# A change to a kernel

A Trainium2 kernel in raw Bass. Each change is traced through the code before it is run; then its result is given, and at the end why.

## The inputs

From the reference program:

~~~python
D_MODEL = 1024
BATCH = 1
SEQ = 1024
DEPTH = 1
DEC_BATCH = 8
DEC_SEQ = 4
PAST_LEN = 512
PAGE_SIZE = 128
HEAD_DIM = 64
MIX_W = D_MODEL
RW_W = MIX_W // 2
ATT_W = MIX_W - RW_W
RW_HEADS = RW_W // HEAD_DIM
ATT_HEADS = ATT_W // HEAD_DIM
IDX_HEADS = 4
IDX_DIM = 64
MAX_TOPK = 256
Q_BLOCK = 128
W_LORA = 64
A_LORA = 64
G_LORA = 128
GN_EPS = 64e-5
LN_EPS = 1e-5
D_FF = 11 * D_MODEL // 4
CONV_W = 3
NUM_BUCKETS = 32
MAX_DISTANCE = 128
DEEPNORM_ALPHA = (2 * DEPTH) ** 0.25
DEEPNORM_BETA = (8 * DEPTH) ** -0.25
SHIFT_COLS = 3 * RW_W + W_LORA + A_LORA + G_LORA
ATT_COLS = 3 * ATT_W + IDX_HEADS * IDX_DIM + IDX_DIM + IDX_HEADS
IN_COLS = SHIFT_COLS + ATT_COLS
kernel_name = 'rwkv7_dsa_hybrid_step'
~~~

The reference program's inputs, by name, type and shape:

~~~text
x_prompt: float32 [1, 1024, 1024]
x_sample: float32 [8, 4, 1024]
cache_k: float32 [1, 40, 128, 8, 64]
cache_v: float32 [1, 40, 128, 8, 64]
cache_kidx: float32 [1, 40, 128, 64]
page_table: int32 [8, 4]
state_wkv: float32 [1, 8, 8, 64, 64]
state_shift: float32 [1, 8, 1, 1792]
state_conv: float32 [1, 8, 2, 2816]
rel_bias: float32 [32, 8]
w_in: float32 [1, 1024, 3652]
shift_mu: float32 [1, 1792]
rw_w0: float32 [1, 512]
rw_w_up: float32 [1, 64, 512]
rw_a0: float32 [1, 512]
rw_a_up: float32 [1, 64, 512]
rw_g_up: float32 [1, 128, 512]
rw_k_k: float32 [1, 512]
rw_k_a: float32 [1, 512]
rw_r_k: float32 [1, 8, 64]
rw_gn_g: float32 [1, 512]
rw_gn_b: float32 [1, 512]
w_out: float32 [1, 1024, 1024]
ln1_g: float32 [1, 1024]
ln1_b: float32 [1, 1024]
ffn_w_up: float32 [1, 1024, 5632]
ffn_conv_w: float32 [1, 3, 2816]
ffn_conv_b: float32 [1, 2816]
ffn_w_down: float32 [1, 2816, 1024]
ln2_g: float32 [1, 1024]
ln2_b: float32 [1, 1024]
~~~

## The kernel

This version passes the check below. Parts that the changes do not touch are left out, as marked.

~~~python
import math
from contextlib import ExitStack
import numpy as np
import concourse.bass as bass
from concourse import mybir
F32 = mybir.dt.float32
F16 = mybir.dt.float16
I32 = mybir.dt.int32
U32 = mybir.dt.uint32
ALU = mybir.AluOpType
ACT = mybir.ActivationFunctionType
AX = mybir.AxisListType
P = 128
DM = 1024
T = 1024
NB, NT = 8, 4
NS = NB * NT
TOK = T + NS
KT = DM // P
D = 64
H = 8
# ... lines 22 to 33 left out
NBUCKET = 32
BIG = 1.0e30
CH3 = TOK // 3
SLAB = 256
XS, WSC = 16.0, 256.0
UN = 1.0 / (XS * WSC)
# ... lines 40 to 45 left out
MX0 = XT0 + KT * TOK
WR0 = MX0 + KT * TOK
NRING, NSTAGE = 4, 2
SW = KT * SLAB
# ... lines 50 to 62 left out
        self.names, self.by, self.nth = {}, [], []
# ... lines 64 to 114 left out
    def token_rows(slab, by, first=1, ahead=None):
# ... lines 116 to 284 left out
def t5_bucket(dist):
# ... lines 286 to 288 left out
    return np.where(n < 16, n, np.minimum(large, NBUCKET - 1))
def constants():
    r = np.arange(P)
# ... lines 292 to 301 left out
    c["sels"] = (r[:, None] // IH == np.arange(NS)[None, :]).astype(f)
    c["hirep"] = np.zeros((P, P), f)
    c["hirep"][:32] = (np.arange(P)[None, :] % 32 == np.arange(32)[:, None])
# ... lines 305 to 310 left out
    c["sum4"] = (r[:, None] % NS == np.arange(NS)[None, :]).astype(f)
# ... lines 312 to 314 left out
for _name, _a in CONSTS.items():
    CONST_AT[_name] = (N_CONST, _a.shape[1])
    N_CONST += _a.shape[1]
N_PAR = 42 + 4 * FT + RWT * NB + FT * NB * 2
def rconstants():
    r = np.arange(P)
    f = np.float32
    j, t = r[:, None] % C, np.arange(C)[None, :]
    before, upto = j < t, j <= t
# ... lines 324 to 328 left out
    c["eye2"] = (r[:, None] % D == np.arange(D)[None, :]).astype(f)
    c["cen"] = (np.eye(P) - (r[:, None] // D == r[None, :] // D) / D).astype(f)
    j, t = r[:, None] % NS, np.arange(NS)[None, :]
# ... lines 332 to 335 left out
    c["bsel"] = (j // NT == np.arange(NB)[None, :]).astype(f)
# ... lines 337 to 339 left out
for _name, _a in RCONSTS.items():
    RCONST_AT[_name] = (N_RCONST, _a.shape[1])
    N_RCONST += _a.shape[1]
def step_kernel(nc, i, o):
    ctx = ExitStack()
    with ctx:
        arena = ctx.enter_context(nc.sbuf_tensor("arena", [P, END], F32))
        banks = [ctx.enter_context(nc.psum_tensor(f"bank{n}", [P, 512], F32)) for n in range(8)]
        def sem(name):
            return ctx.enter_context(nc.semaphore(name))
        def words(at, *shape):
            n = int(np.prod(shape))
            a = arena[:, at:at + n]
            if len(shape) == 2:
                return a.rearrange("p (a b) -> p a b", b=shape[1])
            if len(shape) == 3:
                return a.rearrange("p (a b c) -> p a b c", b=shape[1], c=shape[2])
            if len(shape) == 4:
                return a.rearrange("p (a b c d) -> p a b c d", b=shape[1], c=shape[2], d=shape[3])
            return a
        def halves(at, *shape):
            n = int(np.prod(shape))
            a = arena[:, at:at + n // 2].bitcast(F16)
            if len(shape) == 2:
                return a.rearrange("p (a b) -> p a b", b=shape[1])
            return a
        XH, XL = halves(XT0, KT, TOK), halves(XT0 + KT * TOK // 2, KT, TOK)
        half = KT // 2 * TOK
        MXH = [halves(MX0 + q * half, KT // 2, TOK) for q in range(2)]
        MXL = [halves(MX0 + q * half + half // 2, KT // 2, TOK) for q in range(2)]
        WH = [halves(WR0 + s * SW, KT, SLAB) for s in range(NRING)]
        WL = [halves(WR0 + s * SW + SW // 2, KT, SLAB) for s in range(NRING)]
        STG = [words(WS0 + s * SW, KT * SLAB) for s in range(NSTAGE)]
# ... lines 373 to 376 left out
        def const(*shape):
            at = cursor[0]
            cursor[0] += int(np.prod(shape))
            assert cursor[0] <= G0
            return words(at, *shape)
        CON = const(N_CONST)
        def con(name, *shape):
            at, n = CONST_AT[name]
            a = CON[:, at:at + n]
            if len(shape) == 2:
                return a.rearrange("p (a b) -> p a b", b=shape[1])
# ... lines 388 to 399 left out
        RB = const(2, H)
# ... lines 401 to 410 left out
        RWST = words(IX0 + NIX, 4, CH3)
        SIX = words(IX0 + NIX + 4 * CH3, LS)
        ATS = IX0 + NIX + 4 * CH3 + LS
# ... lines 414 to 417 left out
        QI = words(MX0 + half, 2, TOK)
        KI = words(MX0 + half + 2 * TOK, TOK)
        WIT = words(MX0 + half + 3 * TOK, TOK)
        XF = words(G0, KT, TOK)
        OHT = words(G0 + KT * TOK, 3 * P)
        OHS = words(G0 + KT * TOK + 3 * P, NT, LS)
        RBI = words(G0 + KT * TOK + 3 * P + NT * LS, NT, H * NT)
        RBW = words(G0 + KT * TOK + 3 * P + NT * LS + NT * H * NT, H, P)
        BST = words(IX0, H, 3 * P)
        assert H * 3 * P <= NIX and KT * TOK + 3 * P + NT * LS + NT * H * NT + H * P <= IX0 - G0
        KIP = words(G0 + HP * TOK, NB // 2, PAST)
        QIB = words(G0 + HP * TOK + NB // 2 * PAST, NB // 2, 2 * NT * IH)
        SRL = words(G0 + HP * TOK + NB // 2 * PAST + P, LS)
        PTB = arena[0:1, ATS + 768:ATS + 768 + NB * PG].bitcast(I32)
        PB = words(XT0, 2, 2, T)
        PT = words(XT0 + 4 * T, 2, T)
        MB = words(ATS + 800, 2, 2, 2 * P)
        RSB, RBS, OS = (words(ATS + 800 + 8 * P + 2 * P * k, 2, P) for k in range(3))
        assert ATS + 800 + 14 * P <= END
        MXC = words(ATS, H * TQ, 4)
        NMX = words(ATS + 4 * H * TQ, H * TQ)
        SUM = words(ATS + 5 * H * TQ, H * TQ)
        PARTV = words(ATS, SLAB)
        SKB = [words(WR0 + q * SW, PG, HP, P) for q in range(4)]
        SVB = [words(WR0 + q * SW, PG, H * D) for q in range(4)]
        SP = words(WS0, 2, LS)
        SPT = words(WS0 + 2 * LS, 5, P)
        QBD = words(WS0 + 2 * LS + 5 * P, NB, HP, H * NT)
        AOS = words(WS0 + 2 * LS + 5 * P + NB * HP * H * NT, HP, NS)
# ... lines 447 to 454 stand in the diff
        filled = sem("filled")
        freed = {"act": sem("freed_by_act"), "dve": sem("freed_by_dve")}
        dve_chain, act_chain, pool_chain = sem("dve_chain"), sem("act_chain"), sem("pool_chain")
        tables_ready = sem("tables_ready")
        index_read = sem("index_read")
        kip_in = sem("kip_in")
        kit_out, v_out = sem("kit_out"), sem("v_out")
        pt_in = sem("pt_in")
        qib_ready = sem("qib_ready")
        srl_weighted = sem("srl_weighted")
        bias_out, bias_in = sem("bias_out"), sem("bias_in")
        wis_out, wis_in = sem("wis_out"), sem("wis_in")
        rwst_out = [sem(f"rwst_out{q}") for q in range(4)]
        outs_done = sem("outs_done")
        mask_ready = sem("mask_ready")
        mb_ready, mb_used = sem("mb_ready"), sem("mb_used")
        probs_ready = sem("probs_ready")
        negmax_ready, rsum_ready = sem("negmax_ready"), sem("rsum_ready")
        rsum_spread, heads_hi, heads_lo = sem("rsum_spread"), sem("heads_hi"), sem("heads_lo")
        qbd_ready = sem("qbd_ready")
# ... lines 475 to 513 left out
        def bc(a, n):
            return a.unsqueeze(1).broadcast_to([a.shape[0], n, a.shape[1]])
        def bcl(a, n):
            return a.unsqueeze(2).broadcast_to([a.shape[0], a.shape[1], n])
        def sample_attention_tensor(pe, mm, kind, g):
# ... lines 519 to 543 left out
            def values(g):
# ... lines 545 to 551 left out
                for q in range(4):
                    s = slice(32 * q, 32 * q + 32)
# ... lines 554 to 572 left out
        def sample_attention_scalar(act, kind, g):
# ... lines 574 to 589 left out
            if kind == "sheads":
                b = wait_job(act, ("sat", g))
                for h in range(H):
                    s = slice(D * (h % 2), D * (h % 2) + D)
# ... lines 594 to 596 left out
                if g == 1:
                    emptied(act, ("sat", 1))
                    act.activation(MXH[1][:, :, T:TOK], AOS, ACT.Copy, scale=XS).then_inc(aos_hi, 1)
        def sample_attention_vector(dve, link, kind, g):
# ... lines 601 to 612 left out
            if kind == "sheads" and g == 1:
                dve.wait_ge(aos_hi, 1)
                dve.scalar_tensor_tensor(MXL[1][:, :, T:TOK], AOS, XS, MXH[1][:, :, T:TOK], ALU.mult,
                                         ALU.subtract).then_inc(aos_lo, 1)
        def sample_queries(dve, link):
            dve.wait_ge(slab_lo, SL_OUT)
            link(dve.memset(QBD, 0.0))
            for hp in range(HP):
                for s2 in range(2):
                    s, h = slice(D * s2, D * s2 + D), 2 * hp + s2
# ... lines 623 to 634 left out
        def region(*shape):
            at = cursor[0]
            cursor[0] += int(np.prod(shape))
            return words(at, *shape)
# ... lines 639 to 654 left out
        assert 7680 + HT + HT // 2 <= KT * TOK
        WAUP = words(MX0 + half - 2 * TOK // 2, H * D)
# ... lines 657 to 700 left out
        def rcon(name, *shape):
            at, n = RCONST_AT[name]
            a = RC[:, at:at + n]
            return a.rearrange("p (a b) -> p a b", b=shape[1]) if len(shape) == 2 else a
        MSM, ML, M0T, EYE2 = rcon("msm"), rcon("ml", 5, C), rcon("m0t"), rcon("eye2")
        CEN, ZMSK, ZAM, EYE32, BSEL = (rcon(n) for n in ("cen", "zmsk", "zam", "eye32", "bsel"))
        BOTH = (slice(0, D), slice(D, P))
# ... lines 708 to 770 left out
        def rw_tensor(pe, mm, out_halves):
            low = {"zw": (BOTH[0], 0, WAUP), "za": (BOTH[1], 0, WAUP), "zg": (slice(0, P), 1, GUP)}
# ... lines 773 to 800 left out
            def score_products(i, bp):
                bs = [open_bank(pe, ("sm", i, bp, h)) for h in range(2)]
                for k in range(2):
                    for m in range(2):
                        t = slice(P * (2 * bp + k) + C * m, P * (2 * bp + k) + C * m + C)
# ... lines 806 to 811 left out
            def am(i):
                bs = [open_bank(pe, ("am", i, h)) for h in range(2)]
                for k in range(4):
                    for m in range(2):
                        t = slice(P * k + C * m, P * k + C * m + C)
# ... lines 817 to 944 left out
            def out(_, t):
                out_halves(SL_OUT, range(4, KT), (t,))
            rows_of = lambda h4: slice(NS * h4, NS * h4 + NS)
# ... lines 948 to 1088 left out
        def rw_scalar(act, link, split):
# ... lines 1090 to 1111 left out
            def gate(i):
                c = slice(i // 2, i // 2 + 1)
# ... lines 1114 to 1177 left out
            def fo(i, n):
# ... lines 1179 to 1181 left out
                act.activation(MXH[0][:, i // 2, HT * (i % 2):HT * (i % 2) + HT], NORM[i][4], ACT.Copy, scale=XS).then_inc(fo_hi, 1)
# ... lines 1183 to 1238 left out
            def zfo(_):
                act.wait_ge(zfo_ready, 1)
                act.activation(MXH[0][:, :, T:TOK], ZFO, ACT.Copy, scale=XS).then_inc(zfo_hi, 1)
# ... lines 1242 to 1249 left out
        def rw_vector(dve, link):
# ... lines 1251 to 1289 left out
            def km(i):
                c = slice(i // 2, i // 2 + 1)
# ... lines 1292 to 1327 left out
            def xi(i):
# ... lines 1329 to 1333 left out
                dve.tensor_tensor(x, bc(EYE2, 8), x, ALU.subtract).then_inc(xi_ready, 1)
            def level_update(i, l):
# ... lines 1336 to 1338 left out
                for e in range(2):
# ... lines 1340 to 1342 left out
                    dve.tensor_tensor(own, own, new, ALU.subtract).then_inc(freed["dve"], 1)
# ... lines 1344 to 1378 left out
            def fo(i, n):
                c = slice(i // 2, i // 2 + 1)
# ... lines 1381 to 1389 left out
            def mxl(i):
                t = slice(HT * (i % 2), HT * (i % 2) + HT)
# ... lines 1392 to 1394 left out
                link(dve.scalar_tensor_tensor(MXL[0][:, i // 2, t], NORM[i][4], XS, MXH[0][:, i // 2, t], ALU.mult, ALU.subtract))
# ... lines 1396 to 1398 left out
            def zshift(_):
# ... lines 1400 to 1405 left out
                link(dve.tensor_tensor(ZP, ZP, ZR, ALU.subtract))
# ... lines 1407 to 1413 left out
            def zscan(_):
                dve.wait_ge(zg_ready, 1)
                link(dve.tensor_tensor_scan(flat(ZLL), ZRES, flat(ZA[:, 0:4]), 0.0, ALU.mult, ALU.add))
                dve.tensor_tensor(ZE3, ZLL, ZA[:, 0:4], ALU.subtract).then_inc(zll_ready, 1)
# ... lines 1418 to 1439 left out
            def zsm(_):
# ... lines 1441 to 1446 left out
                dve.tensor_tensor(ZIN, bc(EYE32, 2), ZSM[:, :, 0, :], ALU.subtract).then_inc(zin_ready, 1)
# ... lines 1448 to 1460 left out
            def zy(_):
# ... lines 1462 to 1467 left out
                dve.sem_inc(zy_ready, 1)
# ... lines 1469 to 1483 left out
            def zmxl(_):
                dve.wait_ge(zfo_ready, 1)
                dve.wait_ge(zfo_hi, 1)
                dve.scalar_tensor_tensor(MXL[0][:, :, T:TOK], ZFO, XS, MXH[0][:, :, T:TOK], ALU.mult, ALU.subtract).then_inc(z_done, 1)
# ... lines 1488 to 1524 left out
        PARTO = words(G0 + (TQ + 3) * DM, 2, SLAB)
# ... lines 1526 to 1529 left out
        SIL = words(UP0 + 3 * UPW, UPW)
        HF = words(UP0 + 4 * UPW, 2, TOK)
# ... lines 1532 to 1536 left out
        PARTD = words(UP0 + 3 * DM, 2, SLAB)
        assert (TQ + 3) * DM + 2 * SLAB <= UP0 - G0 and 3 * DM + 2 * SLAB <= END - UP0
# ... lines 1539 to 1553 left out
        def late_sync(sp, load_slab):
# ... lines 1555 to 1558 left out
            sp.dma_start(LN1P.rearrange("p a b -> p (a b)"), i["ln1"].broadcast_to([P, 2 * DM])).then_inc(ln1_in, 16)
# ... lines 1560 to 1576 left out
            sp.dma_start(LN2P.rearrange("p a b -> p (a b)"), i["ln2"].broadcast_to([P, 2 * DM])).then_inc(ln2_in, 16)
# ... lines 1578 to 1583 left out
        def late_tensor(pe, mm, rows, cols, sample_part, sample_sum, token_rows, out_halves):
# ... lines 1585 to 1623 left out
            def down(n, g, t):
# ... lines 1625 to 1629 left out
                out = b[:, SLAB * odd:SLAB * odd + SLAB]
                for k in range(kn):
                    hi, lo = HH[f0 + k][:, P * t:P * t + P], HL[f0 + k][:, P * t:P * t + P]
                    for m, (a, x) in enumerate(((hi, WH[r]), (hi, WL[r]), (lo, WH[r]))):
# ... lines 1634 to 1638 left out
            def down_part(n, g):
# ... lines 1640 to 1642 left out
                for k in range(kn):
                    hi, lo = HH[f0 + k][:, T:TOK], HL[f0 + k][:, T:TOK]
                    for m, (a, x) in enumerate(((hi, WH[r]), (hi, WL[r]), (lo, WH[r]))):
                        i = 3 * (f0 + k) + m
                        s = slice(NS * (i % 4), NS * (i % 4) + NS)
                        last = mm(b[s, 0:SLAB], a, x[:, k, :], i < 4, i >= 3 * FT - 4)
                if g == last_g:
                    last.then_inc(filled, 1)
            def down_sum(n):
                emptied(pe, ("dp", n))
                b = open_bank(pe, ("dn", n, TQ))
                mm(b[0:NS, 0:SLAB], SUM4, PARTD[:, n % 2, :], True, True).then_inc(filled, 1)
            for n in range(3):
                for g, kn in enumerate(DN_G):
                    pe.wait_ge(slab_lo, SL_DN + len(DN_G) * n + g + 1)
# ... lines 1658 to 1664 left out
            pe.wait_ge(slab_lo, NSLAB)
# ... lines 1666 to 1673 left out
        def late_scalar(act, link, split):
            for w in (SL_OUT + 2, SL_OUT + 3, SL_UP, SL_UP + 1):
                split(w)
            for kind, t in ln1_order():
                if kind == "part":
                    continue
                if kind == "up":
                    f, n = t
                    b = wait_job(act, ("col", SL_UP + f, 0, n))
                    act.activation(UPB[:, f % 2, 2 + CH3 * n:2 + CH3 * n + CH3], b[:, 0:CH3], ACT.Copy, scale=UN).then_inc(freed["act"], 1)
# ... lines 1684 to 1689 left out
                for q in range(2):
                    b = wait_job(act, ("t1", t, q))
                    act.activation(XH[:, 4 * q:4 * q + 4, P * t:P * t + tn],
                                   b.rearrange("p (k t) -> p k t", k=4)[:, :, 0:tn], ACT.Copy, scale=XS).then_inc(x1_hi, 1)
            split(SL_UP + 2)
            split(SL_UP + 3)
            for f in range(FT):
# ... lines 1697 to 1701 left out
                for n in range(2 if f < UP_EARLY else 0, 3):
                    b = wait_job(act, ("col", w, 0, n))
                    if n < 2:
                        act.activation(u[:, 2 + CH3 * n:2 + CH3 * n + CH3], b[:, 0:CH3], ACT.Copy,
                                       scale=UN).then_inc(freed["act"], 1)
                    else:
                        act.activation(u[:, 2 + 2 * CH3:2 + T], b[:, 0:T - 2 * CH3], ACT.Copy, scale=UN)
                        act.activation(sampled_up(u, 2, NT), b[:, T - 2 * CH3:CH3].rearrange("p (b t) -> p b t", t=NT),
# ... lines 1710 to 1717 left out
                act.activation(HH[f], HF[:, f % 2, :], ACT.Copy, scale=XS).then_inc(hh_ready, 1)
# ... lines 1719 to 1725 left out
        def layer_norm(dve, link, x, done, par):
            tn = x.shape[0]
# ... lines 1728 to 1731 left out
            link(dve.scalar_tensor_tensor(x, x, LNS[0:tn, 12:13], par[0:tn, 0, :], ALU.subtract, ALU.mult))
# ... lines 1733 to 1735 left out
        def late_vector(dve, link):
            dve.wait_ge(resid_in, 16)
            def residual(n, t):
                tn = P if t < TQ else NS
                b = wait_job(dve, ("row", SL_OUT + n, t))
                x = X1[0:tn, t, SLAB * n:SLAB * n + SLAB]
                dve.scalar_tensor_tensor(x, b[0:tn, 0:SLAB], UN / ALPHA, x, ALU.mult, ALU.add).then_inc(freed["dve"], 1)
            def part(n):
# ... lines 1744 to 1746 left out
                dve.tensor_copy(PARTO[:, n % 2, :], b[:, 0:SLAB]).then_inc(freed["dve"], 1)
# ... lines 1748 to 1755 left out
            for kind, t in ln1_order():
# ... lines 1757 to 1769 left out
                for q in range(2):
                    b = wait_job(dve, ("t1", t, q))
                    dve.wait_ge(x1_hi, 2 * t + q + 1)
                    s = (slice(None), slice(4 * q, 4 * q + 4), slice(P * t, P * t + tn))
                    dve.scalar_tensor_tensor(XL[s], b.rearrange("p (k t) -> p k t", k=4)[:, :, 0:tn], XS, XH[s],
                                             ALU.mult, ALU.subtract).then_inc(freed["dve"], 1)
            link(dve.memset(UPB[:, :, 0:2], 0.0))
            for f in range(FT):
# ... lines 1778 to 1792 left out
                for n in range(3):
                    b = wait_job(dve, ("col", w, 1, n))
                    c0 = CH3 * n
                    cn = CH3 if n < 2 else T - 2 * CH3
                    ins = dve.scalar_tensor_tensor(HF[:, f % 2, c0:c0 + cn], b[:, 0:cn], UN, SIL[:, c0:c0 + cn], ALU.mult, ALU.mult)
                    if n == 2:
                        ins = dve.scalar_tensor_tensor(HF[:, f % 2, T:TOK].rearrange("p (b t) -> p b t", t=NT),
                                                       b[:, cn:CH3].rearrange("p (b t) -> p b t", t=NT), UN,
                                                       sampled_up_shifted(SIL), ALU.mult, ALU.mult)
                    ins.then_inc(freed["dve"], 1)
# ... lines 1803 to 1805 left out
                dve.scalar_tensor_tensor(HL[f], HF[:, f % 2, :], XS, HH[f], ALU.mult, ALU.subtract).then_inc(hl_ready, 1)
            dve.wait_ge(resid_in, 16 * 5)
            dve.wait_ge(ln2_in, 16)
            for n in range(4):
                c = slice(SLAB * n, SLAB * n + SLAB)
# ... lines 1811 to 1813 left out
                dve.tensor_copy(PARTD[:, n % 2, :], b[:, 0:SLAB]).then_inc(freed["dve"], 1)
                for i, t in enumerate((0, TQ, *range(1, TQ // 2)) if n < 3 else DOWN_TILES):
                    b = wait_job(dve, ("dn", n, t))
                    if t == TQ:
                        x, src = Y2S[0:NS, c], b[0:NS, 0:SLAB]
                    elif n < 3:
                        x, src = Y2[:, 2 * t:2 * t + 2, c], b.rearrange("p (t n) -> p t n", t=2)
                    else:
                        x, src = Y2[:, t, c], b[:, 0:SLAB]
# ... lines 1823 to 1846 left out
        def stages_tensor(pe, mm, rows, cols, sample_part, sample_sum, token_rows, qk, transposes, values):
            def out_halves(w, ks, ts):
                r = w % NRING
                if ks[0] == 4:
                    pe.wait_ge(heads_lo, len(UNITS))
                    pe.wait_ge(aos_lo, 1)
                    pe.wait_ge(slab_lo, w + 1)
                for t in ts:
                    tn = P if t < TQ else NS
                    b = open_bank(pe, ("row", w, t)) if ks[0] == 4 else bank(("row", w, t))
                    for k in ks:
                        hi, lo = MXH[k // 4][:, k % 4, P * t:P * t + tn], MXL[k // 4][:, k % 4, P * t:P * t + tn]
                        for m, (a, x) in enumerate(((hi, WH[r]), (hi, WL[r]), (lo, WH[r]))):
                            last = mm(b[0:tn, 0:SLAB], a, x[:, k, :], k == 4 and m == 0, k == 3 and m == 2)
# ... lines 1861 to 1877 left out
        def stages_vector(dve, rw, link):
            for step in rw_order():
                rw(*step)
            dve.sem_inc(mx_ready, 1)
            late_vector(dve, link)
        def stages_gpsimd(pool, split, pages):
            rw = rw_gpsimd(pool, split)
            for step in rw_order():
                rw(*step)
            late_gpsimd(pool, split)
        block = ctx.enter_context(nc.Block())
        IJ = [(j, k0, min(512, P * (j + 1) - k0)) for j, k0 in INDEX_BLOCKS]
        def parts(j):
            w = P * (j + 1)
            near = min(2 * P, w)
            out = [(w - near, near, 0, 0)]
            if w > near:
                first = min(w - near, 2 * P)
                out.append((0, first, 0, 2 * P))
                if w - near > first:
                    out.append((first, w - near - first, 1, 0))
            return out
        @block.sync
        def _(sp):
            def load_slab(w):
                if w >= NSTAGE:
# ... lines 1904 to 1915 stand in the diff
            sp.dma_start(PTB, i["page_table"]).then_inc(pt_in, 16)
            sp.dma_start(OHS[0:NBUCKET], i["ohs"]).then_inc(tables_in, 16)
            load_slab(2)
            emptied(sp, ("bias", H - 1))
            sp.dma_start(biasd, BST.rearrange("p a b -> p (a b)")).then_inc(bias_out, 16)
            sp.wait_ge(bias_out, 16)
            skew = bass.AP(biasd.tensor, biasd.offset + P - 1, [[3 * P * H - 1, P], [3 * P, H], [1, 2 * P]])
            sp.dma_start(BIAS, skew).then_inc(bias_in, 16)
            load_slab(3)
            emptied(sp, ("col", SL_KI, 0, 2))
            sp.dma_start(o["kit"], KI[0:D, :]).then_inc(kit_out, 16)
            for w in range(4, SL_RW + 5):
                if w == SL_RW + 1:
                    emptied(sp, ("row", SL_V + 1, TQ - 1))
                    sp.dma_start(o["v"][0:T].rearrange("(t p) n -> p t n", p=P), VT[:, 0:TQ, :]).then_inc(v_out, 16)
                    sp.dma_start(o["v"][T:TOK], VT[0:NS, TQ, :]).then_inc(v_out, 16)
                load_slab(w)
            rw_n = 0
            for w in range(SL_RW, SL_RW + 7):
                if w + 5 < SL_OUT:
                    load_slab(w + 5)
                for m in range(2):
                    for n in range(3):
                        emptied(sp, ("col", w, m, n))
                        sp.dma_start(prw[2 * (w - SL_RW) + m, :, CH3 * n:CH3 * n + CH3],
# ... lines 1941 to 1958 left out
        def _(pe):
            def mm(out, lhsT, rhs, start, stop):
                return nc.tensor.matmul(out, lhsT, rhs, start=start, stop=stop, skip_group_check=True)
            def bias(h):
                b = open_bank(pe, ("bias", h))
                g = slice(NBUCKET * (h % 4), NBUCKET * (h % 4) + NBUCKET)
                mm(b[:, 0:3 * P], RBW[g, h, :], OHT[g, :], True, True).then_inc(filled, 1)
            def sbias(k):
                k0, kn = ((0, PAST), (PAST, NS))[k]
                b = open_bank(pe, ("sbias", k))
                for q in range(NT):
                    last = mm(b[0:H * NT, 0:kn], RBI[0:NBUCKET, q, :], OHS[0:NBUCKET, q, k0:k0 + kn], q == 0, q == NT - 1)
# ... lines 1971 to 1979 left out
            def cols(w, ms=(0, 1), ns=range(3)):
                pe.wait_ge(slab_lo, w + 1)
                r = w % NRING
                for m in ms:
                    for n in ns:
                        b = open_bank(pe, ("col", w, m, n))
                        last = three(b[:, 0:CH3], [(WH[r][:, k, P * m:P * m + P], WL[r][:, k, P * m:P * m + P],
                                                    XH[:, k, CH3 * n:CH3 * n + CH3], XL[:, k, CH3 * n:CH3 * n + CH3])
                                                   for k in range(KT)], CH3)
                        last.then_inc(filled, 1)
            def rows(w, lo, hi, c0=0, cn=SLAB, ts=range(TQ + 1)):
                pe.wait_ge(slab_lo, w + 1)
                r = w % NRING
                for t in ts:
                    tn = P if t < TQ else NS
                    b = open_bank(pe, ("row", w, t))
                    last = three(b[0:tn, 0:cn], [(hi(k)[:, P * t:P * t + tn], lo(k)[:, P * t:P * t + tn],
                                                  WH[r][:, k, c0:c0 + cn], WL[r][:, k, c0:c0 + cn])
                                                 for k in range(KT)], cn)
                    last.then_inc(filled, 1)
            def sample_part(w, lo, hi):
                pe.wait_ge(slab_lo, w + 1)
                r = w % NRING
                b = open_bank(pe, ("part", w))
                for k in range(KT):
                    h, l = hi(k)[:, T:TOK], lo(k)[:, T:TOK]
                    for m, (a, x) in enumerate(((h, WH[r]), (h, WL[r]), (l, WH[r]))):
                        n = 3 * k + m
                        g = slice(NS * (n % 4), NS * (n % 4) + NS)
                        last = mm(b[g, 0:SLAB], a, x[:, k, :], n < 4, n >= 3 * KT - 4)
                last.then_inc(filled, 1)
            def sample_sum(w, part):
                emptied(pe, ("part", w))
                b = open_bank(pe, ("row", w, TQ))
                mm(b[0:NS, 0:SLAB], SUM4, part, True, True).then_inc(filled, 1)
            def token_rows(w, lo, hi, part, first=1):
                sample_part(w, lo, hi)
                rows(w, lo, hi, ts=(first,))
                sample_sum(w, part)
# ... lines 2019 to 2038 stand in the diff
            first_cols(SL_QI)
            pe.wait_ge(slab_lo, SL_KI + 1)
            for n in range(3):
                b = open_bank(pe, ("col", SL_KI, 0, n))
                kw = lambda a, k: a[SL_KI % NRING][:, k, D:D + P]
                three(b[:, 0:CH3], [(kw(WH, k), kw(WL, k), XH[:, k, CH3 * n:CH3 * n + CH3], XL[:, k, CH3 * n:CH3 * n + CH3])
                                    for k in range(KT)], CH3).then_inc(filled, 1)
            def index_weights():
                b = open_bank(pe, ("wi", 0))
                for t in range(TQ + 1):
                    tn = P if t < TQ else NS
                    last = nc.tensor.transpose(b[0:tn, IH * t:IH * t + IH], WIT[D:D + IH, P * t:P * t + tn], IDN[D:D + IH, D:D + IH])
                last.then_inc(filled, 1)
            pe.wait_ge(consts_in, 32)
            emptied(pe, ("col", SL_KI, 0, 2))
            for n, (j, k0, kn) in enumerate(IJ):
                for h in range(IH):
                    b = open_bank(pe, ("index", j, k0, h))
                    s = slice(D * (h % 2), D * (h % 2) + D)
                    mm(b[:, 0:kn], QI[s, h // 2, P * j:P * j + P], KI[s, k0:k0 + kn], True, True).then_inc(filled, 1)
                    if (n, h) == WI_STEP:
                        index_weights()
                if n == 2:
                    pe.wait_ge(tables_in, 16)
# ... lines 2063 to 2083 left out
            def qk(u):
# ... lines 2085 to 2089 left out
                for n, (k0, kn, q, c) in enumerate(ps):
                    for h in (2 * hp, 2 * hp + 1):
                        s = slice(D * (h % 2), D * (h % 2) + D)
# ... lines 2093 to 2105 left out
            def values(u):
# ... lines 2107 to 2113 left out
                for k in range(j + 1):
                    for h2 in range(2):
                        c = slice(D * (2 * hp + h2), D * (2 * hp + h2) + D)
# ... lines 2117 to 2122 left out
        def _(act):
            chain = [0]
            def link(ins):
                chain[0] += 1
                ins.then_inc(act_chain, 1)
# ... lines 2128 to 2130 left out
                b = wait_job(act, ("sbias", k))
                act.activation(SBIAS[0:H * NT, k0:k0 + kn], b[0:H * NT, 0:kn], ACT.Copy).then_inc(freed["act"], 1)
            def split(w):
                s, r = w % NSTAGE, w % NRING
                act.wait_ge(slab_in[s], 16 * (w // NSTAGE + 1))
                if w >= NRING:
                    slab_free(act, w - NRING)
                act.activation(WH[r].rearrange("p a b -> p (a b)"), STG[s], ACT.Copy, scale=WSC).then_inc(slab_hi, 1)
                act.activation(STG[s], STG[s], ACT.Copy, scale=WSC).then_inc(slab_scaled, 1)
            rw_n = [0]
            def cols(w, dst, ms=(0, 1)):
                for m in ms:
                    for n in range(3):
                        b = wait_job(act, ("col", w, m, n))
                        if dst is None:
                            k = rw_n[0]
                            if k >= 4:
                                act.wait_ge(rwst_out[k % 4], 16 * (k // 4))
                            d = RWST[:, k % 4, :]
                            rw_n[0] += 1
# ... lines 2151 to 2160 stand in the diff
            for n in range(3):
                s = slice(CH3 * n, CH3 * n + CH3)
                b = wait_job(act, ("col", SL_KI, 0, n))
# ... lines 2164 to 2170 stand in the diff
                    b = wait_job(act, ("index", j, k0, h))
                    if n >= 3:
                        act.wait_ge(index_read, n - 2)
                    act.activation(RL[:, n % 3, 0:kn], b[:, 0:kn], ACT.Relu, scale=D ** -0.5).then_inc(freed["act"], 1)
                    n += 1
                    if (nb, h) == WI_STEP:
                        b = wait_job(act, ("wi", 0))
                        act.activation(WI[0:NS, TQ, :], b[0:NS, IH * TQ:IH * (TQ + 1)], ACT.Copy)
                        act.activation(WI[:, 0:TQ, :], b[:, 0:IH * TQ].rearrange("p (t h) -> p t h", h=IH), ACT.Copy).then_inc(freed["act"], 1)
                if nb in BIAS_STEPS:
                    sbias(BIAS_STEPS[nb][1])
            for k, (k0, kn) in enumerate(((0, PAST), (PAST, NS))):
                b = wait_job(act, ("sindex", k))
                act.activation(SRL[:, k0:k0 + kn], b[:, 0:kn], ACT.Relu, scale=D ** -0.5).then_inc(freed["act"], 1)
            for w in (SL_V, SL_V + 1):
                for t in (0, "part", 1, TQ, *range(2, TQ)):
                    if w == SL_V and t == "part":
                        split(3)
                    if w == SL_V and t == 2:
                        split(4)
                    if t == "part":
# ... lines 2192 to 2194 left out
                        act.activation(PARTV, b[:, 0:SLAB], ACT.Copy).then_inc(freed["act"], 1)
# ... lines 2196 to 2198 left out
                    act.activation(VT[0:tn, t, SLAB * (w - SL_V):SLAB * (w - SL_V) + SLAB], b[0:tn, 0:SLAB], ACT.Copy,
# ... lines 2200 to 2215 left out
            for kind, u in att_order():
# ... lines 2217 to 2228 left out
                if kind == "ex":
                    j, hp = UNITS[u]
                    for h2 in range(2):
                        n = 2 * u + h2
                        act.wait_ge(negmax_ready, u + 1)
                        act.activation(PB[:, u % 2, h2, 0:P * (j + 1)], PB[:, u % 2, h2, 0:P * (j + 1)], ACT.Exp, scale=-1.0,
                                       bias=NMX[:, n:n + 1], accum_out=SUM[:, n:n + 1]).then_inc(probs_ready, 1)
                if kind == "av":
                    j, hp = UNITS[u]
                    b = wait_job(act, ("av", j, hp))
                    act.activation(RBS[:, u % 2, :], b[:, P:2 * P], ACT.Copy).then_inc(rsum_spread, 1)
                if kind == "mx":
                    j, hp = UNITS[u]
                    emptied(act, ("av", j, hp))
                    act.activation(MXH[1][:, hp, P * j:P * j + P], OS[:, u % 2, :], ACT.Copy, scale=XS).then_inc(heads_hi, 1)
            stages_scalar(act, rw, link, split)
        @block.vector
        def _(dve):
            chain = [0]
            def link(ins):
# ... lines 2249 to 2265 stand in the diff
            for q in range(NT):
                last = dve.tensor_copy(RBI[0:NBUCKET, q, q:H * NT:NT], RBR[0:NBUCKET, :])
            last.then_inc(tables_ready, 1)
            emptied(dve, ("col", SL_QI, 1, 2))
            link(dve.memset(QIB, 0.0))
            for s2 in range(2):
                for h in range(IH):
                    src = QI[D * (h % 2):D * (h % 2) + D, h // 2, T:TOK].rearrange("p (g s t) -> p g s t", s=2, t=NT)
                    dst = QIB[D * s2:D * s2 + D, :, :].rearrange("p g (s t h) -> p g s t h", s=2, t=NT)
                    dve.tensor_copy(dst[:, :, s2, :, h], src[:, :, s2, :]).then_inc(qib_ready, 1)
            emptied(dve, ("wi", 0))
            dve.wait_ge(bias_out, 16)
            n = 0
            for (j, k0, kn) in IJ:
                for h in range(IH):
                    emptied(dve, ("index", j, k0, h))
                    d = IX[:, off(j) + k0:off(j) + k0 + kn]
                    src, wt = RL[:, n % 3, 0:kn], WI[:, j, h:h + 1]
                    if h == 0:
                        ins = dve.tensor_scalar(d, src, wt, None, ALU.mult)
                    else:
                        ins = dve.scalar_tensor_tensor(d, src, wt, d, ALU.mult, ALU.add)
                    ins.then_inc(index_read, 1)
# ... lines 2289 to 2309 left out
            def select(tiles):
# ... lines 2311 to 2333 left out
                for bit in range(31):
                    link(dve.tensor_tensor(cand_i, cur_i, BITC.bitcast(I32).broadcast_to([P, n]), ALU.bitwise_or))
# ... lines 2336 to 2346 left out
                for k, (a, w, _, _) in enumerate(tiles):
# ... lines 2348 to 2353 left out
                    link(dve.tensor_scalar(a, eq, 1.0, BIG, ALU.subtract, ALU.mult))
                dve.sem_inc(mask_ready, 2)
            JUNK = arena[:, MX0 + half:MX0 + half + off(TQ) // 2].bitcast(mybir.dt.bfloat16)
            RWTMP = words(MX0 + half + 2112, 2 * T)
# ... lines 2358 to 2363 left out
            for kind, u in att_order():
# ... lines 2365 to 2368 left out
                if kind == "lg":
# ... lines 2370 to 2374 left out
                    for qq in range(ps[-1][2] + 1):
                        for h2 in range(2):
                            r = 2 * u + h2
                            b = wait_job(dve, ("lg", j, 2 * hp + h2, qq))
                            for n, (k0, kn, q, c) in enumerate(ps):
                                if q == qq:
                                    m = MB[:, u % 2, h2, 0:kn] if n == 0 else IX[:, off(j) + k0:off(j) + k0 + kn]
                                    ins = dve.tensor_tensor_reduce(
                                        PB[:, u % 2, h2, k0:k0 + kn], b[:, c:c + kn], m, -(D ** -0.5), 3.0e38,
                                        ALU.add, ALU.min, MXC[:, r, n:n + 1])
                            ins.then_inc(freed["dve"], 1)
# ... lines 2386 to 2398 left out
                                b = wait_job(dve, ("pt", j, 2 * hp + h2, q))
                                dve.tensor_copy(PT[:, h2, 512 * q:512 * q + P * len(bs)], b[:, 0:P * len(bs)]).then_inc(freed["dve"], 1)
                if kind == "av":
                    j, hp = UNITS[u]
                    dve.wait_ge(rsum_spread, u + 1)
                    if u >= 2:
                        dve.wait_ge(heads_lo, u - 1)
                    b = wait_job(dve, ("av", j, hp))
                    dve.tensor_tensor(OS[:, u % 2, :], b[:, 0:P], RBS[:, u % 2, :], ALU.mult).then_inc(freed["dve"], 1)
                if kind == "mx":
                    j, hp = UNITS[u]
                    dve.wait_ge(heads_hi, u + 1)
                    dve.scalar_tensor_tensor(MXL[1][:, hp, P * j:P * j + P], OS[:, u % 2, :], XS, MXH[1][:, hp, P * j:P * j + P],
                                             ALU.mult, ALU.subtract).then_inc(heads_lo, 1)
            stages_vector(dve, rw, link)
        @block.gpsimd
        def _(pool):
            pages = lambda b, g: pool.value_load(PTB[0:1, PG * b + g:PG * b + g + 1], min_val=0, max_val=NPOOL - 1)
            def split(w):
                s, r = w % NSTAGE, w % NRING
# ... lines 2419 to 2428 stand in the diff
                        split(2)
                    pool.dma_start(KIP[D * (b % 2):D * (b % 2) + D, b // 2, P * g:P * g + P],
                                   i["kidx"][bass.ds(pages(b, g), 1), :, :].rearrange("a d s -> (a d) s")
                                   ).then_inc(kip_in, 16)
            emptied(pool, ("wi", 0))
            pool.dma_start(wis, WI[0:NS, TQ, :]).then_inc(wis_out, 16)
            pool.wait_ge(wis_out, 16)
            pool.dma_start(WIS, wis.rearrange("s (h a) -> (s h) a", a=1)).then_inc(wis_in, 16)
            for w in range(3, SL_OUT):
                split(w)
            pool.wait_ge(mask_ready, 1)
            pool.wait_ge(bias_in, 16)
            for u, (j, hp) in enumerate(UNITS):
                if u >= 2:
                    jj, hh = UNITS[u - 2]
                    emptied(pool, ("lg", jj, 2 * hh + 1, 0))
                near = min(2, j + 1) * P
                pool.tensor_tensor(MB[:, u % 2, :, 0:near], bc(IX[:, off(j + 1) - near:off(j + 1)], 2),
                                   BIAS[:, 2 * hp:2 * hp + 2, 2 * P - near:2 * P], ALU.add).then_inc(mb_ready, 1)
            stages_gpsimd(pool, split, pages)
def one_hot(dist):
    b = t5_bucket(dist)
    return np.stack([((b == n) & (dist >= 0)) for n in range(NBUCKET)]).astype(np.float32)
def lay_out(v):
# ... lines 2453 to 2455 left out
    slab = lambda m: m.reshape(-1, P, m.shape[1]).transpose(1, 0, 2)
# ... lines 2457 to 2461 left out
    slabs = np.zeros((NSLAB, P, KT, SLAB), np.float32)
# ... lines 2463 to 2467 left out
    for n in range(2):
        for s, c0 in ((SL_V, v0), (SL_Q, q0), (SL_K, k0)):
            slabs[s + n] = slab(w_in[:, c0 + SLAB * n:c0 + SLAB * n + SLAB])
    for n in range(7):
        slabs[SL_RW + n] = slab(w_in[:, SLAB * n:SLAB * n + SLAB])
    for n in range(4):
        slabs[SL_OUT + n] = slab(w["w_out"][0][:, SLAB * n:SLAB * n + SLAB])
    for f in range(FT):
        slabs[SL_UP + f, :, :, 0:P] = slab(up[:, P * f:P * f + P])
        slabs[SL_UP + f, :, :, P:SLAB] = slab(up[:, FF + P * f:FF + P * f + P])
    for n in range(4):
        k = 0
        for g, kn in enumerate(DN_G):
            slabs[SL_DN + len(DN_G) * n + g, :, 0:kn] = slab(down[P * k:P * (k + kn), SLAB * n:SLAB * n + SLAB])
            k += kn
    par = [tiles(w["shift_mu"][0]), tiles(w["rw_w0"][0]), tiles(w["rw_a0"][0]), tiles(w["rw_k_k"][0]), tiles(w["rw_k_a"][0]),
           tiles(w["rw_r_k"][0].reshape(-1)), tiles(w["rw_gn_g"][0]), tiles(w["rw_gn_b"][0])]
    par += [tiles(w["ffn_conv_w"][0][n]) for n in range(3)] + [tiles(w["ffn_conv_b"][0])]
    par.append(w["state_shift"][0, :, 0].T.reshape(RWT, P, NB).transpose(1, 0, 2).reshape(P, -1))
    par.append(w["state_conv"][0].reshape(NB * 2, FT, P).transpose(2, 1, 0).reshape(P, -1))
    r = w["rel_bias"]
# ... lines 2489 to 2496 stand in the diff
        "kcache": w["cache_k"][0].reshape(NPOOL, P, HP, P).transpose(0, 3, 2, 1),
        "rconsts": np.concatenate(list(RCONSTS.values()), 1),
        "w_up": w["rw_w_up"][0], "a_up": w["rw_a_up"][0], "g_up": w["rw_g_up"][0],
        "wkv": w["state_wkv"][0].reshape(NB, HP, 2, 8, 8 * D).transpose(1, 0, 2, 3, 4).reshape(HP, P, 8, D),
        "ln1": np.concatenate([w["ln1_g"][0], w["ln1_b"][0]])[None], "ln2": np.concatenate([w["ln2_g"][0], w["ln2_b"][0]])[None],
        "vcache": w["cache_v"][0].reshape(NPOOL, P, H * D),
    }
OUTS = {"kt": (P, HP, TOK), "kit": (D, TOK), "v": (TOK, H * D), "prw": (RWT, P, TOK), "wkv_p": (HP, P, D), "wkv_s": (HP, P, 8, D),
        "y": (TOK, DM), "conv": (P, FT, 2 * (NB + 1))}
def assemble(got):
    kt = got["kt"].transpose(2, 1, 0).reshape(TOK, H, D)
    v = got["v"].reshape(TOK, H, D)
    ki = got["kit"].T
    last = got["prw"].reshape(SHIFT, TOK)
    cn = got["conv"].reshape(P, FT, NB + 1, 2).transpose(2, 3, 1, 0).reshape(NB + 1, 2, FF)
    out = (got["y"][None, :T], got["y"][T:].reshape(NB, NT, DM),
           kt[:T][None, None], v[:T][None, None], ki[:T][None, None],
           got["wkv_p"].reshape(H, D, D).transpose(0, 2, 1)[None, None],
           last[:, T - 1][None, None, None], cn[:1][None],
           kt[T:].reshape(1, NB, NT, H, D), v[T:].reshape(1, NB, NT, H, D), ki[T:].reshape(1, NB, NT, D),
           got["wkv_s"].reshape(HP, NB, 2, D, D).transpose(1, 0, 2, 3, 4).reshape(1, NB, H, D, D),
           last[:, T + NT - 1::NT].T[None, :, None], cn[1:][None])
    return tuple(np.ascontiguousarray(a) for a in out)
def kernel(**inputs):
# ... lines 2521 to 2524 left out
    ins = {name: nc.dram_tensor(name, a.shape, mybir.dt.from_np(a.dtype), kind="ExternalInput").ap()
           for name, a in arrays.items()}
    outs = {name: nc.dram_tensor(name, shape, F32, kind="ExternalOutput").ap() for name, shape in OUTS.items()}
    step_kernel(nc, ins, outs)
    r = run_bass_kernel_spmd(nc, [arrays], core_ids=[0])
    return assemble({name: r.results[0][name] for name in OUTS})
~~~

## The check

Each version is built for the chip and then run in the instruction-level simulator with its race detector on. The run must end, and the outputs must be finite and agree with the reference within bounds. A version can fail by a data race, a semaphore race, a deadlock, NaN or inf, wrong values, a read of memory that it has not written, or a refusal by the build. The simulator fills memory that was never written with NaN and refuses most reads of bytes that still belong to an earlier tile.

## Change 1, to the kernel above

~~~diff
--- before.py
+++ after.py
@@ -447,8 +447,8 @@
         SST = words(WS0 + 2 * LS + 5 * P + NB * HP * H * NT + HP * NS, 2, 8)
         SAO = words(WS0 + 2 * LS + 5 * P + NB * HP * H * NT + HP * NS + 16, H * D)
         consts_in = sem("consts_in")
-        tables_in, lookup_in = sem("tables_in"), sem("lookup_in")
-        x_in = [sem(f"x_in{q}") for q in range(4)]
+        tables_in, lookup_in, first_low = sem("tables_in"), sem("lookup_in"), sem("first_low")
+        x_in = [sem(f"x_in{k}") for k in range(KT)]
         x_hi, x_lo = sem("x_hi"), sem("x_lo")
         slab_in = [sem(f"slab_in{s}") for s in range(NSTAGE)]
         slab_hi, slab_scaled, slab_lo = sem("slab_hi"), sem("slab_scaled"), sem("slab_lo")
@@ -1904,12 +1904,11 @@
                     sp.wait_ge(slab_hi, w - NSTAGE + 1)
                     sp.wait_ge(slab_lo, w - NSTAGE + 1)
                 sp.dma_start(STG[w % NSTAGE], i["slabs"][w]).then_inc(slab_in[w % NSTAGE], 16)
+            sp.dma_start(RB, i["rb"]).then_inc(lookup_in, 16)
+            sp.dma_start(OHT, i["oht"]).then_inc(lookup_in, 16)
             load_slab(0)
-            for g in range(4):
-                sp.dma_start(RB[NBUCKET * g:NBUCKET * g + NBUCKET], i["rb"]).then_inc(lookup_in, 16)
-                sp.dma_start(OHT[NBUCKET * g:NBUCKET * g + NBUCKET], i["oht"]).then_inc(lookup_in, 16)
-            for q in range(4):
-                sp.dma_start(XF[:, 2 * q:2 * q + 2, :], i["xt"][:, 2 * q:2 * q + 2, :]).then_inc(x_in[q], 16)
+            for k in range(KT):
+                sp.dma_start(XF[:, k, :], i["xt"][:, k, :]).then_inc(x_in[k], 16)
             load_slab(1)
             sp.dma_start(CON, i["consts"]).then_inc(consts_in, 16)
             sp.dma_start(PAR, i["params"]).then_inc(consts_in, 16)
@@ -2019,20 +2018,21 @@
                 rows(w, lo, hi, ts=range(first + 1, TQ))
             xh, xl = (lambda k: XH[:, k, :]), (lambda k: XL[:, k, :])
             def first_cols(w):
-                pe.wait_ge(slab_lo, w + 1)
+                pe.wait_ge(first_low, 1)
                 r = w % NRING
                 bs = [(m, n, open_bank(pe, ("col", w, m, n))) for m in range(2) for n in range(3)]
-                for q in range(4):
-                    pe.wait_ge(x_lo, q + 1)
+                for k in range(KT):
+                    pe.wait_ge(x_lo, k + 1)
+                    if k == KT // 2:
+                        pe.wait_ge(slab_lo, w + 1)
                     for m, n, b in bs:
                         c, s = slice(P * m, P * m + P), slice(CH3 * n, CH3 * n + CH3)
-                        for k in (2 * q, 2 * q + 1):
-                            mm(b[:, 0:CH3], WH[r][:, k, c], XH[:, k, s], k == 0, False)
-                            mm(b[:, 0:CH3], WH[r][:, k, c], XL[:, k, s], False, False)
-                            last = mm(b[:, 0:CH3], WL[r][:, k, c], XH[:, k, s], False, k == KT - 1)
-                        if q == 3:
+                        mm(b[:, 0:CH3], WH[r][:, k, c], XH[:, k, s], k == 0, False)
+                        mm(b[:, 0:CH3], WH[r][:, k, c], XL[:, k, s], False, False)
+                        last = mm(b[:, 0:CH3], WL[r][:, k, c], XH[:, k, s], False, k == KT - 1)
+                        if k == KT - 1:
                             last.then_inc(filled, 1)
-            pe.wait_ge(lookup_in, 16 * 8)
+            pe.wait_ge(lookup_in, 16 * 2)
             pe.wait_ge(tables_ready, 1)
             for h in range(H):
                 bias(h)
@@ -2151,10 +2151,12 @@
                         else:
                             d = dst(m)[:, CH3 * n:CH3 * n + CH3]
                         act.activation(d, b[:, 0:CH3], ACT.Copy, scale=UN).then_inc(freed["act"], 1)
-            split(0)
-            for q in range(4):
-                act.wait_ge(x_in[q], 16)
-                act.activation(XH[:, 2 * q:2 * q + 2, :], XF[:, 2 * q:2 * q + 2, :], ACT.Copy, scale=XS).then_inc(x_hi, 1)
+            act.wait_ge(slab_in[0], 16)
+            act.activation(WH[0].rearrange("p a b -> p (a b)"), STG[0], ACT.Copy, scale=WSC).then_inc(slab_hi, 1)
+            act.sem_inc(slab_scaled, 1)
+            for k in range(KT):
+                act.wait_ge(x_in[k], 16)
+                act.activation(XH[:, k, :], XF[:, k, :], ACT.Copy, scale=XS).then_inc(x_hi, 1)
             split(1)
             cols(SL_QI, lambda m: QI[:, m, :])
             split(2)
@@ -2164,7 +2166,7 @@
                 act.activation(KI[0:D, s], b[0:D, 0:CH3], ACT.Copy, scale=UN)
                 act.activation(KI[D:P, s], b[0:D, 0:CH3], ACT.Copy, scale=UN)
                 act.activation(WIT[D:D + IH, s], b[D:D + IH, 0:CH3], ACT.Copy, scale=UN * IH ** -0.5).then_inc(freed["act"], 1)
-            act.wait_ge(x_lo, 4)
+            act.wait_ge(x_lo, KT)
             n = 0
             for nb, (j, k0, kn) in enumerate(IJ):
                 for h in range(IH):
@@ -2249,17 +2251,25 @@
                 chain[0] += 1
                 ins.then_inc(dve_chain, 1)
                 dve.wait_ge(dve_chain, chain[0])
-            dve.wait_ge(lookup_in, 16 * 8)
+            dve.wait_ge(lookup_in, 16 * 2)
             link(dve.tensor_tensor(RBR, RB[:, 0, :], RB[:, 1, :], ALU.subtract))
             link(dve.tensor_scalar(RBR, RBR, float(D) ** 0.5, None, ALU.mult))
             dve.tensor_copy(RBW, bcl(RBR, P)).then_inc(tables_ready, 1)
             for h in range(H):
                 b = wait_job(dve, ("bias", h))
                 dve.tensor_copy(BST[:, h, :], b[:, 0:3 * P]).then_inc(freed["dve"], 1)
-            for q in range(4):
-                dve.wait_ge(x_hi, q + 1)
-                dve.scalar_tensor_tensor(XL[:, 2 * q:2 * q + 2, :], XF[:, 2 * q:2 * q + 2, :], XS,
-                                         XH[:, 2 * q:2 * q + 2, :], ALU.mult, ALU.subtract).then_inc(x_lo, 1)
+            def first_slab_low(half):
+                c = slice(KT * SLAB // 2 * half, KT * SLAB // 2 * (half + 1))
+                flat_of = lambda a: a.rearrange("p a b -> p (a b)")[:, c]
+                dve.wait_ge(slab_hi, 1)
+                ins = dve.scalar_tensor_tensor(flat_of(WL[0]), STG[0][:, c], WSC, flat_of(WH[0]), ALU.mult, ALU.subtract)
+                ins.then_inc(slab_lo if half else first_low, 1)
+            first_slab_low(0)
+            for k in range(KT):
+                if k == 2:
+                    first_slab_low(1)
+                dve.wait_ge(x_hi, k + 1)
+                dve.scalar_tensor_tensor(XL[:, k, :], XF[:, k, :], XS, XH[:, k, :], ALU.mult, ALU.subtract).then_inc(x_lo, 1)
             dve.wait_ge(consts_in, 32)
             dve.tensor_scalar(OMKA, KAP, -1.0, 1.0, ALU.mult, ALU.add)
             link(dve.memset(RBI[0:NBUCKET], 0.0))
@@ -2419,10 +2429,9 @@
                 pool.wait_ge(slab_scaled, w + 1)
                 pool.tensor_tensor(WL[r].rearrange("p a b -> p (a b)"), STG[s],
                                    WH[r].rearrange("p a b -> p (a b)"), ALU.subtract).then_inc(slab_lo, 1)
-            split(0)
             split(1)
             pool.wait_ge(pt_in, 16)
-            pool.wait_ge(x_lo, 4)
+            pool.wait_ge(x_lo, KT)
             for b in range(NB):
                 for g in range(PG):
                     if PG * b + g == PAGES_AHEAD:
@@ -2489,8 +2498,8 @@
     return {
         "xt": x.T.reshape(KT, P, TOK).transpose(1, 0, 2), "x": x, "slabs": slabs.reshape(NSLAB, P, KT * SLAB),
         "consts": np.concatenate(list(CONSTS.values()), 1), "params": np.concatenate(par, 1),
-        "rb": np.stack([r, np.broadcast_to(r[NBUCKET - 1], r.shape)], 1),
-        "oht": one_hot(2 * P - 1 - np.arange(3 * P)),
+        "rb": np.tile(np.stack([r, np.broadcast_to(r[NBUCKET - 1], r.shape)], 1), (4, 1, 1)),
+        "oht": np.tile(one_hot(2 * P - 1 - np.arange(3 * P)), (4, 1)),
         "ohs": np.stack([one_hot(np.concatenate([PAST + q - np.arange(PAST), q - np.arange(NS) % NT])) for q in range(NT)], 1),
         "page_table": w["page_table"].reshape(1, -1),
         "kidx": w["cache_kidx"][0].transpose(0, 2, 1),
~~~

### Trace

1. The hunks, in order.
 - Semaphores: `first_low` is new; `x_in` grows from 4 entries to KT = 8.
 - Sync: RB and OHT arrive as one DMA each on `lookup_in` (8 increments of 16 become 2), ahead of slab 0; XF arrives in 8 DMAs, one `x_in[k]` each.
 - `first_cols`: waits on `first_low`, walks k = 0..7 with `x_lo >= k+1`, and waits `slab_lo >= w+1` at k = 4.
 - Scalar: `split(0)` becomes one activation into WH[0] (`slab_hi`) plus `act.sem_inc(slab_scaled, 1)`; the in-place scaling of STG[0] goes; XH is written in 8 pieces; the later `x_lo` wait becomes KT.
 - Vector: `lookup_in` count 32; `first_slab_low(0)` and `(1)` write WL[0] from STG[0] and WH[0]; XL in 8 pieces.
 - Pool: `split(0)` removed; `x_lo` wait is KT.
 - Host: `rb` and `oht` tiled four times along the first axis.

2. Lookup tables. Does RB still receive all 128 partitions? `np.stack([r, ...], 1)` has 32 rows of [2, 8]; tiling by (4, 1, 1) gives [128, 2, 8], matching `RB = const(2, H)`. `oht` goes from [32, 384] to [128, 384], matching `OHT = words(..., 3 * P)`. Row 32g+n equals row n, as the four old DMAs gave. Two DMAs add 32, and both PE and DVE wait for 16 * 2, the full total, so neither table can be half landed. This closes.

3. X pieces. `x_in[k]` receives one DMA of 16, and ACT waits for 16 on each. ACT writes XH[:, k, :] and raises `x_hi` to k+1; DVE waits `x_hi >= k+1` before reading XH and XF piece k, then raises `x_lo`. For k = 0 the values are 1 and 1, for k = 4 they are 5 and 5, for k = 7 they are 8 and 8. The printed waiters for everything (`act.wait_ge(x_lo, KT)` and `pool.wait_ge(x_lo, KT)`) want 8. Pool writes KIP in the region of XF only after 8, so the last XF read is over. This closes for the printed lines.

4. Low half of slab 0 by DVE. Columns: KT * SLAB // 2 = 8 * 256 // 2 = 1024, so half 0 is [0, 1024), k = 0..3, and half 1 is k = 4..7. `first_cols` reads WL[0] for k = 0..3 after `first_low >= 1`, and k = 4 comes after the `slab_lo` wait. Each half computes STG * 256 - WH, the same value as the scaled STG minus WH. DVE waits `slab_hi >= 1`, and `slab_hi` is attached to the WH[0] activation. That activation itself waited for `slab_in[0]`, so the staged data is present. The operands are f32 and f16 in SBUF with equal shapes [128, 1024], and the output is f16 in SBUF. The start partition is 0 for all of them. Legal.

5. Does the bare `act.sem_inc(slab_scaled, 1)` mislead anyone? The Trainium skill's PSUM page warns that a sequencer increment is not a completion signal. The only waiter at value 1 would have been Pool's `split(0)`, which is gone. Pool's `split(1)` waits for 2; the second unit is attached to the in-place scaling of STG[1]. ACT's `slab_scaled` count stays w+1 after slab w. It closes.

6. Accumulation in `first_cols`. Six banks stay open over 8 values of k; start is on k = 0's first product and stop on k = 7's last. The groups sit in different banks, and `filled` is raised six times, at k = 7 only, in (m, n) order as before. It closes.

7. Can the start hang? ACT needs only `slab_in[0]`, `x_in` and `slab_in[1]` before `cols`. DVE needs `lookup_in`, the bias jobs from PE, then `slab_hi` and `x_hi`. PE needs `lookup_in`, `tables_ready`, `first_low`, banks that DVE drains, then `x_lo` and `slab_lo`. SP reaches `load_slab(1)` without waiting. `load_slab(2)` waits `slab_hi >= 1` and `slab_lo >= 1`, both reachable. No cycle.

8. Who raises `slab_lo` now? DVE: `ins.then_inc(slab_lo if half else first_low, 1)` in `first_slab_low(1)`. Pool: `.then_inc(slab_lo, 1)` in `split(1)` onwards. Previously Pool's own `split(0)` preceded its `split(1)`, so value 1 meant slab 0 and value 2 meant both. Is Pool's first increment now held behind DVE's? Pool's `split(1)` waits only for `slab_scaled >= 2`. ACT provides that after its bare increment and `split(1)`, and ACT before that point waits on `slab_in[0]`, `x_in[0..7]` and `slab_in[1]`, all DMA. Since 1 < NRING, `slab_free` is not called for slab 1. Nothing in this path waits for `x_lo`, `first_low` or any DVE increment.

9. DVE reaches `first_slab_low(1)` after eight bias copies, `first_slab_low(0)` and XL pieces 0 and 1. If DVE is behind, Pool raises `slab_lo` from 0 to 1 while DVE has yet to read half 1 of STG[0].

10. Who waits for value 1? First, PE at k = 4. It has already waited `x_lo >= 5`; the fifth XL piece is issued after `first_slab_low(1)` on DVE, whose queue is strict FIFO by the skill's PSUM page. That protects the bytes, and when PE reaches this wait DVE's increment has already met it.

11. Second, SP in `load_slab(2)`: `sp.wait_ge(slab_hi, 1)` and `sp.wait_ge(slab_lo, 1)`, then a DMA into STG[0]. Is there another guard? Between `load_slab(1)` and `load_slab(2)` SP issues CON, PAR, PTB and OHS loads, and no printed line waits for DVE. With Pool's increment arriving first, `slab_lo` reads 1 and slab 2 lands on STG[0] while DVE's `first_slab_low(1)` still needs its columns 1024..2047. The wait thus has two unordered increments that can meet it, and one leaves the data unprotected.

12. Later counts. `slab_lo >= 2` needs DVE's unit and Pool's `split(1)` unit, unless Pool runs ahead through `split(2)`. `split(2)` needs slab 2, loaded after value 1, and ACT reaches its `split(2)` after `cols(SL_QI)`, which needs PE through `x_lo >= 8`. By then DVE's unit is in. The disorder is limited to value 1.

13. Weighing. Tables, X pieces, halves, accumulation and progress close. The fault is `slab_lo` shared by DVE and Pool with nothing ordering DVE's half 1 before Pool's `split(1)`. On usual timings DVE is probably earlier, since Pool needs slab 1 and ACT's whole X phase, so values would likely come out right. The race detector should nonetheless object to the unordered increments behind `slab_lo >= 1`. The same fault could be reported as a data race on STG[0], but the semaphore is met first. The forecast is a semaphore race; a pass remains possible if the detector judges only the order that occurred.

Verdict before the run: it fails with a semaphore race (chance of passing: 17 in 100).

### Result

The version failed with a semaphore race.

~~~text
SemaphoreRace: Pool (I-22202) increments semaphore 118:slab_lo from 1 to 2 and is not ordered after SP (I-70)'s wait for it >= 1, which can be met by DVE (I-18691) (incremented it to 1) and also by this update: on hardware the wait may pass after either.
~~~

## Trying a fix

Step 11 found it. SP (I-70) is `load_slab(2)`'s wait for `slab_lo` >= 1; DVE (I-18691), `first_slab_low(1)`, met it; Pool (I-22202), `split(1)`'s update from 1 to 2, is ordered after neither. Pool must follow DVE's increment.

~~~diff
--- before.py
+++ after.py
@@ -2430,4 +2430,5 @@
                 pool.tensor_tensor(WL[r].rearrange("p a b -> p (a b)"), STG[s],
                                    WH[r].rearrange("p a b -> p (a b)"), ALU.subtract).then_inc(slab_lo, 1)
+            pool.wait_ge(slab_lo, 1)
             split(1)
             pool.wait_ge(pt_in, 16)
~~~

Pool cannot raise `slab_lo` until DVE's second half has raised it to 1, so its update is ordered after the increment that SP's and PE's waits for 1 count. All counts stay. The added wait closes no cycle: DVE reaches that half through `lookup_in`, the bias jobs, `slab_hi` and `x_hi`, none of which needs Pool in the printed lines. The remaining risk is a fault hidden behind the first, perhaps at a left-out waiter on `x_lo` or `slab_scaled`. Chance of passing: 88 in 100.

The patched version passed the check.

The run confirms that `pool.wait_ge(slab_lo, 1)` closes the race and that nothing deadlocks; the patched version was not run on a chip. It cures the fault, since only DVE can now raise `slab_lo` to 1. The try's "Pool must follow DVE's increment" does not call for Pool's own wait on `slab_lo`: ordering Pool's increment after SP's wait for 1 would also have been safe. It gives up any overlap of Pool's `split(1)` subtraction with the work of DVE up to the end of `first_slab_low(1)`. The printed lines show no second place to mend.

## Why change 1 failed

The rule, read from the message and the run together: an increment that a wait for at least a count did not count, but that can meet it in place of one it did count, must be ordered after that wait or after the increments that it counted. Before the change Pool alone raised `slab_lo` here, slab 0 before slab 1, so its own program order supplied this.

On a chip the failing code permits Pool first: SP could then load slab 2 over `STG[0]` while DVE still reads columns 1024 to 2047. That schedule was not run, and it needs DVE to lag ACT's eight X pieces and `split(1)`.

The trace in hindsight. The forecast before the first run was right. Steps 8 and 11 decided it, and they hold: two raisers of `slab_lo`, and SP's wait for 1 before slab 2. The list in step 3 is incomplete: "The printed waiters for everything (`act.wait_ge(x_lo, KT)` and `pool.wait_ge(x_lo, KT)`) want 8" omits PE, whose `pe.wait_ge(x_lo, k + 1)` also reaches 8 at k = 7; this changes nothing. The result settles the doubt in step 13 whether the detector judges only the order that occurred: it reported the race although DVE came first. Step 13's possible data race on `STG[0]` has the same root and is removed in the patched version.

To carry over. When part of a job moves to another engine but keeps a shared counting semaphore, find every wait for the value between the moved increment and the other raiser's next one, and check that the latter is ordered after the moved increment or after each such wait.
